# A change to a kernel

A Trainium2 kernel in raw Bass for eight cores. Each change is traced through the code before it is run; then its result is given, and at the end why.

## The inputs

From the reference program:

~~~python
D_MODEL = 1024
BATCH = 8
SEQ = 4096
DEPTH = 1
PLE_DIM = 256
D_FF = 2816
D_MIX = D_MODEL
CHUNK = 128
GM_HEADS = 4
GM_HEAD_DIM = 128
GM_WIDTH = GM_HEADS * GM_HEAD_DIM
SB_HEADS = 8
SB_HEAD_DIM = 64
SB_WIDTH = SB_HEADS * SB_HEAD_DIM
SB_BLOCK = 128
MIX_IN_WIDTH = 2 * GM_WIDTH + 3 * SB_WIDTH
EPS = 1e-6
kernel_name = "hybrid_gmlp_stickbreaking_macaron_block"
def setup_inputs(seed: int = 0) -> dict:
    key = jax.random.key(seed)
    ks = jax.random.split(key, 18)
    f32 = jnp.float32
    def nrm(k, shape, fan_in):
        return jax.random.normal(k, shape, f32) * (fan_in ** -0.5)
    def gain(k, shape):
        return jnp.ones(shape, f32) + 0.05 * jax.random.normal(k, shape, f32)
    return {
        "x": jax.random.normal(ks[0], (BATCH, SEQ, D_MODEL), f32),
        "p": jax.random.normal(ks[1], (DEPTH, BATCH, SEQ, PLE_DIM), f32),
        "ffn1_norm": gain(ks[2], (DEPTH, D_MODEL)),
        "ffn1_w_in": nrm(ks[3], (DEPTH, D_MODEL, 2 * D_FF), D_MODEL),
        "ffn1_w_out": nrm(ks[4], (DEPTH, D_FF, D_MODEL), D_FF),
        "mix_norm": gain(ks[5], (DEPTH, D_MODEL)),
        "w_mix_in": nrm(ks[6], (DEPTH, D_MODEL, MIX_IN_WIDTH), D_MODEL),
        "gmlp_v_norm": gain(ks[7], (DEPTH, GM_WIDTH)),
        "gmlp_w_s": nrm(ks[8], (DEPTH, GM_HEADS, CHUNK, CHUNK), CHUNK),
        "gmlp_b": jnp.ones((DEPTH, GM_HEADS, CHUNK), f32) + 0.1 * jax.random.normal(ks[9], (DEPTH, GM_HEADS, CHUNK), f32),
        "w_mix_out": nrm(ks[10], (DEPTH, D_MIX, D_MODEL), D_MIX),
        "ffn2_norm": gain(ks[11], (DEPTH, D_MODEL)),
        "ffn2_w_in": nrm(ks[12], (DEPTH, D_MODEL, 2 * D_FF), D_MODEL),
        "ffn2_w_out": nrm(ks[13], (DEPTH, D_FF, D_MODEL), D_FF),
        "ple_norm": gain(ks[14], (DEPTH, D_MODEL)),
        "ple_w_gate": nrm(ks[15], (DEPTH, D_MODEL, D_MODEL), D_MODEL),
        "ple_w_proj": nrm(ks[16], (DEPTH, PLE_DIM, D_MODEL), PLE_DIM),
        "final_norm": gain(ks[17], (D_MODEL,)),
    }
~~~

## The kernel

This version passes the check below. Parts that the changes do not touch are left out, as marked.

~~~python
import numpy as np
import concourse.bass as bass
import concourse.mybir as mybir
from concourse.bass_utils import run_bass_kernel_spmd
F32 = mybir.dt.float32
BF16 = mybir.dt.bfloat16
AF = mybir.ActivationFunctionType
ALU = mybir.AluOpType
D = 1024
DFF = 2816
NFF = DFF // 128
T = 512
EPS = 1e-6
RING = 12
NF = 3
NP = 4
NA = 3
NKV = 3
DELAY = 1
EARLY = 0.94
ENGS = ("pe", "act", "dve", "pool", "sp")
class Res:
    __slots__ = ("name", "w", "r")
    def __init__(self, name):
        self.name = name
        self.w = None
        self.r = {}
class Op:
    __slots__ = ("eng", "seq", "fn", "waits", "needed", "dma", "val")
class Sched:
    def __init__(self):
        self.q = {e: [] for e in ENGS}
        self.ncomp = {e: 0 for e in ENGS}
        self.obs = {e: {} for e in ENGS}
        self.dma_cnt = {}
    def op(self, eng, fn, reads=(), writes=(), dma=None, extra=()):
        o = Op()
        o.eng = eng
        o.fn = fn
        o.dma = dma
        o.needed = False
        o.val = 0
        waits = {}
        obs = self.obs[eng]
        def need(p):
            if p.dma is None:
                key = p.eng
                if p.eng == eng and eng == "pe" and dma is None:
                    return
            else:
                key = "dma:" + p.dma
            if obs.get(key, 0) >= p.seq:
                return
            cur = waits.get(key)
            if cur is None or cur.seq < p.seq:
                waits[key] = p
        for r in reads:
            if r.w is not None:
                need(r.w)
        for w in writes:
            if w.w is not None:
                need(w.w)
            for p in w.r.values():
                need(p)
        for p in extra:
            need(p)
        for key, p in waits.items():
            obs[key] = p.seq
            p.needed = True
        o.waits = list(waits.values())
        if dma is None:
            self.ncomp[eng] += 1
            o.seq = self.ncomp[eng]
            key = eng
        else:
            self.dma_cnt[dma] = self.dma_cnt.get(dma, 0) + 1
            o.seq = self.dma_cnt[dma]
            key = "dma:" + dma
        for r in reads:
            cur = r.r.get(key)
            if cur is None or cur.seq < o.seq:
                r.r[key] = o
        for w in writes:
            w.w = o
            w.r = {}
        self.q[eng].append(o)
        return o
    def emit(self, nc, block):
        sems = {e: nc.alloc_semaphore("s_" + e) for e in ENGS}
        dsems = {c: nc.alloc_semaphore("d_" + c) for c in self.dma_cnt}
# ... lines 91 to 115 left out
class Buf:
    __slots__ = ("ap", "res", "chan")
    def __init__(self, ap, res, chan=None):
        self.ap = ap
        self.res = res if isinstance(res, list) else [res]
        self.chan = chan
def f_mm(out, lhsT, rhs, start, stop, skip=False):
    if skip:
        return lambda e: e.matmul(out, lhsT, rhs, start=start, stop=stop, skip_group_check=True)
    return lambda e: e.matmul(out, lhsT, rhs, start=start, stop=stop)
def f_act(out, in_, func, bias=None, scale=None, accum_out=None):
    kw = {}
    if bias is not None:
        kw["bias"] = bias
    if scale is not None:
        kw["scale"] = scale
    if accum_out is not None:
        kw["accum_out"] = accum_out
    return lambda e: e.activation(out, in_, func, **kw)
def f_copy(out, in_):
    return lambda e: e.tensor_copy(out, in_)
def f_acopy(out, in_):
    return lambda e: e.activation(out, in_, AF.Copy)
def f_tt(out, in0, in1, op):
    return lambda e: e.tensor_tensor(out, in0, in1, op)
def f_ts(out, in0, s1, s2, op0, op1=None):
    if op1 is None:
        return lambda e: e.tensor_scalar(out, in0, s1, None, op0)
    return lambda e: e.tensor_scalar(out, in0, s1, s2, op0, op1)
def f_stt(out, in0, scalar, in1, op0, op1):
    return lambda e: e.scalar_tensor_tensor(out, in0, scalar, in1, op0, op1)
def f_scan(out, in0, in1, init, op0, op1):
    return lambda e: e.tensor_tensor_scan(out, in0, in1, init, op0, op1)
def f_dmat(out, in_):
    return lambda e: e.dma_start_transpose(out=out, in_=in_)
def f_memset(ap, v):
    return lambda e: e.memset(ap, v)
def f_dma(out, in_):
    return lambda e: e.dma_start(out=out, in_=in_)
def tile_unit_order():
# ... lines 156 to 168 left out
    for oc in range(4):
# ... lines 170 to 172 left out
    for qc in range(4):
        order.append(("mi_q", qc))
    for kc in range(4):
# ... lines 176 to 185 left out
    return order
def unit_cols(u):
    if u[0] == "out":
        return (min(u[3] * 8 + 8, NFF) - u[3] * 8) * 128
    return 1024
def build(NT, interleave_on=True):
    nc = bass.Bass("TRN2", target_bir_lowering=False)
    S_TOK = NT * T
    def din(name, shape):
        return nc.dram_tensor(name, shape, F32, kind="ExternalInput").ap()
    order = tile_unit_order()
    NU = len(order)
# ... lines 198 to 200 left out
    wpk_d = din("wpk", [NU, 128, 1024])
# ... lines 202 to 205 left out
    outT_d = nc.dram_tensor("outT", [D, S_TOK], F32, kind="ExternalOutput").ap()
    uidx = {u: i for i, u in enumerate(order)}
    wscr = nc.dram_tensor("wscr", [NU, 128, 1024], BF16).ap()
    hscr = nc.dram_tensor("hscr", [NT, D, T], F32).ap()
    kvscr = nc.dram_tensor("kvscr", [NT, 128, 4096], BF16).ap()
    off = [(nc.sbuf_base + 63) // 64 * 64]
    top = nc.sbuf_top
    def salloc(name, shape, dtype, at=None):
        esz = 4 if dtype == F32 else 2
        n = 1
        for s in shape[1:]:
            n *= s
        nbytes = n * esz
        if at is None:
            o = off[0]
            off[0] += (nbytes + 63) // 64 * 64
            assert off[0] <= top, "SBUF overflow %d > %d" % (off[0], top)
        else:
            o = at
        return nc.alloc_sbuf_tensor_at(name, shape, dtype, offset=o), o
    scanm, _ = salloc("scanm", [128, 640], BF16)
    ones_bf, _ = salloc("ones_bf", [128, 128], BF16)
    ones_bf = ones_bf[:, :]
    g32, _ = salloc("g32", [128, 40], F32)
    gvg, _ = salloc("gvg", [128, 512], F32)
    bbc, _ = salloc("bbc", [128, 4, 128], F32)
    wsT, _ = salloc("wsT", [128, 4, 128], BF16)
    ssq, _ = salloc("ssq", [128, 4], F32)
    rs1, _ = salloc("rs1", [128, 4], F32)
    junk, _ = salloc("junk", [128, 4], F32)
    biasc, _ = salloc("biasc", [128, 4], F32)
    kvcur, _ = salloc("kvcur", [128, 4, 1024], BF16)
    kvb = [salloc("kvb%d" % i, [128, 1024], BF16)[0] for i in range(NKV)]
    qT, _ = salloc("qT", [128, 4, T], BF16)
    hTb = [salloc("hT%d" % i, [128, 8, T], F32)[0] for i in range(3)]
    xnT, _ = salloc("xnT", [128, 8, T], BF16)
    mixedT, _ = salloc("mixedT", [128, 8, T], BF16)
    pT, _ = salloc("pT", [128, 2, T], BF16)
    hid, scr_off = salloc("hid", [128, NFF, T], BF16)
    efb = [salloc("ef%d" % i, [128, T], F32)[0] for i in range(2)]
    sqb = [salloc("sq%d" % i, [128, T], BF16)[0] for i in range(8)]
    rrb = [salloc("rr%d" % i, [128, T], F32)[0] for i in range(2)]
    stp = [salloc("stp%d" % i, [128, T], F32)[0] for i in range(2)]
    ring = [salloc("ring%d" % i, [128, 1024], BF16)[0] for i in range(RING)]
    Pb = [salloc("P%d" % i, [128, 2, T + 1], F32)[0] for i in range(NP)]
    Ab = [salloc("A%d" % i, [128, 2, T], BF16)[0] for i in range(NA)]
    ATb = [salloc("AT%d" % i, [128, 8, T], BF16)[0] for i in range(2)]
    fst_t = [salloc("fst%d" % i, [128, 1024], F32)[0] for i in range(NF)]
    cst = salloc("cst", [128, 768], F32, at=scr_off)[0]
    wsm = salloc("wsm", [128, 4, 128], F32, at=scr_off + 4096)[0]
    scr_res = [Res("scr%d" % i) for i in range(NFF)]
    guT = salloc("guT", [128, 4, T], BF16, at=scr_off)[0]
    guT_res = [scr_res[i] for i in range(4)]
    gvn = salloc("gvn", [128, 4, T], BF16, at=scr_off + 4096)[0]
    gvn_res = [scr_res[4 + i] for i in range(4)]
    print("SBUF used %d of %d" % (off[0], top))
    zp = [nc.alloc_psum_tensor("zp%d" % i, [128, 1024], F32) for i in range(2)]
    hbank = [nc.alloc_psum_tensor("bank%d" % i, [128, 512], F32) for i in range(4, 8)]
    banks = [zp[0][:, 0:512], zp[0][:, 512:1024], zp[1][:, 0:512], zp[1][:, 512:1024]] + [b[:, :] for b in hbank]
    bank_res = [Res("bank%d" % i) for i in range(8)]
    R_const = Res("const")
    R_g = Res("g32")
    hT_resb = [[Res("hT%d_%d" % (i, k)) for k in range(8)] for i in range(3)]
    xnT_res = [Res("xnT%d" % k) for k in range(8)]
    mixedT_res = [Res("mixedT%d" % k) for k in range(8)]
    qT_res = [Res("qT%d" % k) for k in range(4)]
    kvcur_res = [Res("kvcur%d" % k) for k in range(4)]
    kvb_res = [Res("kvb%d" % k) for k in range(NKV)]
    kvscr_res = [Res("kvscr%d" % t) for t in range(NT)]
    hscr_res = [[Res("hscr%d_%d" % (t, g)) for g in range(4)] for t in range(NT)]
    P_res = [Res("P%d" % i) for i in range(NP)]
    A_res = [Res("A%d" % i) for i in range(NA)]
    AT_res = [[Res("AT%d_%d" % (i, b)) for b in range(4)] for i in range(2)]
    pT_res = [Res("pT%d" % k) for k in range(2)]
    ef_res = [Res("ef%d" % i) for i in range(2)]
    gvt = efb[0]
    gvt_res = ef_res[0]
    sq_res = [Res("sq%d" % i) for i in range(8)]
    rr_res = [Res("rr%d" % i) for i in range(2)]
    stp_res = [Res("stp%d" % i) for i in range(2)]
    ring_res = [Res("ring%d" % i) for i in range(RING)]
    ssq_res = Res("ssq")
    rs1_res = Res("rs1")
    junk_res = Res("junk")
    misc_res = Res("misc")
    wscr_res = [Res("wscr%d" % i) for i in range(NU)]
    fst = [(fst_t[i], [Res("fst%d" % i)]) for i in range(NF)]
    cast_eng = ("dve", "pool", "act")
    class DrySched:
        def op(self, *a, **k):
            return None
    class DryRing:
        def __init__(self):
            self.stream = []
        def get(self, u):
            self.stream.append(u)
            return Buf(ring[0], ring_res[0])
        def prime(self):
            pass
    counts = {}
    def program(S, rg, dry):
        class BankPool:
            def __init__(self, ids):
                self.ids = ids
                self.i = 0
            def next(self):
                b = self.ids[self.i % len(self.ids)]
                self.i += 1
                return Buf(banks[b], bank_res[b])
        allbanks = BankPool(list(range(8)))
        pools = {}
        pools["side"] = BankPool([5, 6, 7])
        evac_i = [0]
        mode = {"inter": False}
        def evac_eng():
            evac_i[0] += 1
            if mode["inter"]:
                return "dve"
            return "act" if evac_i[0] % 2 else "dve"
        def emit_copy(eng, out, in_, reads, writes):
            if eng == "act":
                S.op("act", f_acopy(out, in_), reads=reads, writes=writes)
            else:
                S.op(eng, f_copy(out, in_), reads=reads, writes=writes)
        S.op("sp", f_dma(cst[:, :], cst_d[:, :]), writes=scr_res[0:4], dma="c0")
        S.op("sp", f_dma(g32[:, :], norms_d[:, :]), writes=[R_g], dma="c1")
        S.op("sp", f_dma(gvg[:, :], gvn_d.partition_broadcast(128)), writes=[misc_res], dma="c2")
        S.op("sp", f_dma(bbc[:, :, :].rearrange("p h t -> p (h t)"), gb_d.partition_broadcast(128)), writes=[misc_res], dma="c3")
        S.op("sp", f_dma(wsm[:, :, :], gws_d[:, :, :]), writes=scr_res[4:6], dma="c4")
        rg.prime()
        S.op("dve", f_memset(ones_bf, 1.0), writes=[R_const])
        S.op("dve", f_memset(biasc[:, 0:1], 1024.0 * EPS), writes=[R_const])
        S.op("dve", f_memset(biasc[:, 1:2], 512.0 * EPS), writes=[R_const])
        S.op("dve", f_memset(biasc[:, 2:4], 1.0), writes=[R_const])
        S.op("dve", f_copy(scanm[:, :], cst[:, 128:768]), reads=scr_res[0:4], writes=[R_const])
        S.op("dve", f_ts(g32[:, :], g32[:, :], 32.0, None, ALU.mult), reads=[R_g], writes=[R_g])
        S.op("dve", f_ts(gvg[:, :], gvg[:, :], float(np.sqrt(512.0)), None, ALU.mult), reads=[misc_res], writes=[misc_res])
        for h in range(4):
            S.op("dve", f_tt(wsT[:, h, :], wsm[:, h, :], cst[:, 0:128], ALU.mult), reads=scr_res[0:6], writes=[misc_res])
        rr_i = [0]
        def square(hb, k):
            S.op("act", f_act(sqb[k][:, :], hTb[hb][:, k, :], AF.Square), reads=[hT_resb[hb][k]], writes=[sq_res[k]])
        def warm_ln():
            S.op("act", f_act(junk[:, 0:1], biasc[:, 2:3], AF.Ln), reads=[R_const], writes=[junk_res])
        def norm_scale(bp):
            ssb = bp.next()
            r = rr_i[0] % 2
            rr_i[0] += 1
            for k in range(8):
                S.op("pe", f_mm(ssb.ap, ones_bf, sqb[k][:, :], k == 0, k == 7), reads=[sq_res[k], R_const], writes=ssb.res)
            S.op("act", f_act(rrb[r][:, :], ssb.ap, AF.Ln, bias=biasc[:, 0:1]), reads=ssb.res + [R_const], writes=[rr_res[r]])
            S.op("act", f_act(rrb[r][:, :], rrb[r][:, :], AF.Exp, scale=-0.5), reads=[rr_res[r]], writes=[rr_res[r]])
            return r
        def norm_apply(ni, hb, k, r, out, out_res):
            S.op("dve", f_stt(out, hTb[hb][:, k, :], g32[:, ni * 8 + k:ni * 8 + k + 1], rrb[r][:, :], ALU.mult, ALU.mult),
                 reads=[hT_resb[hb][k], rr_res[r], R_g], writes=[out_res])
        def norm(ni, hb, bp, r=None):
            if r is None:
                r = norm_scale(bp)
            for k in range(8):
                norm_apply(ni, hb, k, r, xnT[:, k, :], xnT_res[k])
        def proj_group(us, src, src_res, bp):
            ws = [rg.get(u) for u in us]
            bks = [bp.next() for _ in us]
# ... lines 370 to 375 left out
        def step_pending():
            if pending:
                try:
                    next(pending[0])
                except StopIteration:
                    pending.pop(0)
        def proj8(w, src, src_res, bank):
            for k in range(8):
                S.op("pe", f_mm(bank.ap, w.ap[:, k * 128:(k + 1) * 128], src[:, k, :], k == 0, k == 7),
                     reads=w.res + [src_res[k]], writes=bank.res)
        def ffn_gen(fi, ni, hb, bp, r=None):
            hT = hTb[hb]
            hT_res = hT_resb[hb]
            norm(ni, hb, bp, r)
            yield
            first = proj_group([("in", fi, 0, 0), ("in", fi, 0, 1), ("in", fi, 1, 0)], xnT, xnT_res, bp)
            yield
            for c in range(NFF):
                if c == 0:
                    bg, bu = first[0], first[1]
                else:
                    if c == 1:
                        bg = first[2]
                    else:
                        wg = rg.get(("in", fi, c, 0))
                        bg = bp.next()
                        proj8(wg, xnT, xnT_res, bg)
                        yield
                    wu = rg.get(("in", fi, c, 1))
                    bu = bp.next()
                    proj8(wu, xnT, xnT_res, bu)
                i = c % 2
                ef = efb[i][:, :]
                er = [ef_res[i]]
                S.op("act", f_act(ef, bg.ap, AF.Sigmoid), reads=bg.res, writes=er)
                S.op("dve", f_tt(ef, ef, bg.ap, ALU.mult), reads=er + bg.res, writes=er)
                S.op("dve", f_tt(hid[:, c, :], ef, bu.ap, ALU.mult), reads=er + bu.res, writes=[scr_res[c]])
                step_pending()
                yield
            while pending:
                step_pending()
            for j in range(8):
                by = bp.next()
                for piece in range(3):
                    w = rg.get(("out", fi, j, piece))
                    c0 = piece * 8
                    c1 = min(c0 + 8, NFF)
                    for c in range(c0, c1):
                        ci = c - c0
                        S.op("pe", f_mm(by.ap, w.ap[:, ci * 128:(ci + 1) * 128], hid[:, c, :], c == 0, c == NFF - 1),
                             reads=w.res + [scr_res[c]], writes=by.res)
                    if piece < 2:
                        yield
                S.op("dve", f_stt(hT[:, j, :], by.ap, 0.5, hT[:, j, :], ALU.mult, ALU.add), reads=by.res + [hT_res[j]], writes=[hT_res[j]])
                if j == 7:
                    warm_ln()
                square(hb, j)
                if j < 7:
                    yield
        def load_x(ti):
            hb = ti % 2
            for g in range(4):
                S.op("sp", f_dma(hTb[hb][:, 2 * g:2 * g + 2, :],
                                 xT_d[g * 256:(g + 1) * 256, ti * T:(ti + 1) * T].rearrange("(k p) t -> p k t", p=128)),
                     writes=[hT_resb[hb][2 * g], hT_resb[hb][2 * g + 1]], dma="x%d" % g)
        def h_pieces(ti, g):
            return hscr[ti, g * 256:(g + 1) * 256, :].rearrange("(k p) t -> p k t", p=128)
        def spill_h(ti):
            hb = ti % 2
            for g in range(4):
                S.op("sp", f_dma(h_pieces(ti, g), hTb[hb][:, 2 * g:2 * g + 2, :]),
                     reads=[hT_resb[hb][2 * g], hT_resb[hb][2 * g + 1]], writes=[hscr_res[ti][g]], dma="hs%d" % g)
        def load_h(ti, hb):
            for g in range(4):
                S.op("sp", f_dma(hTb[hb][:, 2 * g:2 * g + 2, :], h_pieces(ti, g)), reads=[hscr_res[ti][g]],
                     writes=[hT_resb[hb][2 * g], hT_resb[hb][2 * g + 1]], dma="hl%d" % g)
        def front_gen(ti, bp, r=None):
            for _ in ffn_gen(0, 0, ti % 2, bp, r):
                yield
            norm(1, ti % 2, bp)
            yield
        def run(gen):
            n = 0
            for _ in gen:
                n += 1
            return n
        def mix_front(ti, nxt):
            hb = ti % 2
            bp = allbanks
            for oc in range(4):
                w = rg.get(("mi_u", oc))
                bk = bp.next()
                proj8(w, xnT, xnT_res, bk)
                S.op("act", f_act(guT[:, oc, :], bk.ap, AF.Gelu), reads=bk.res, writes=[guT_res[oc]])
            wv = [rg.get(("mi_gv", kp)) for kp in range(4)]
            for tb in range(4):
                bk = bp.next()
                for k in range(8):
                    w = wv[k // 2]
                    S.op("pe", f_mm(bk.ap, xnT[:, k, tb * 128:(tb + 1) * 128], w.ap[:, (k % 2) * 512:(k % 2 + 1) * 512], k == 0, k == 7),
                         reads=w.res + [xnT_res[k]], writes=bk.res)
                S.op("act", f_act(gvn[:, tb, :], bk.ap, AF.Gelu), reads=bk.res, writes=[gvn_res[tb]])
                S.op("act", f_act(efb[1][:, :], gvn[:, tb, :], AF.Square, accum_out=ssq[:, tb:tb + 1]),
                     reads=[gvn_res[tb]], writes=[ef_res[1], ssq_res])
            S.op("act", f_act(rs1[:, 0:4], ssq[:, 0:4], AF.Ln, bias=biasc[:, 1:2]), reads=[ssq_res, R_const], writes=[rs1_res])
            S.op("act", f_act(rs1[:, 0:4], rs1[:, 0:4], AF.Exp, scale=-0.5), reads=[rs1_res], writes=[rs1_res])
            for tb in range(4):
                S.op("dve", f_stt(gvn[:, tb, :], gvn[:, tb, :], rs1[:, tb:tb + 1], gvg[:, :], ALU.mult, ALU.mult),
                     reads=[gvn_res[tb], rs1_res, misc_res], writes=[gvn_res[tb]])
            for qc in range(4):
                w = rg.get(("mi_q", qc))
                bk = bp.next()
                proj8(w, xnT, xnT_res, bk)
                if qc % 2:
                    S.op("act", f_act(qT[:, qc, :], bk.ap, AF.Copy, scale=0.125), reads=bk.res, writes=[qT_res[qc]])
                else:
                    S.op("dve", f_ts(qT[:, qc, :], bk.ap, 0.125, None, ALU.mult), reads=bk.res, writes=[qT_res[qc]])
            for kc in range(4):
                w = rg.get(("mi_k", kc))
                bk = bp.next()
                proj8(w, xnT, xnT_res, bk)
                emit_copy(evac_eng(), kvcur[:, kc, 0:512], bk.ap, bk.res, [kvcur_res[kc]])
            for k in range(8):
                square(nxt, k)
            pre_r.append(norm_scale(bp))
            wv = [rg.get(("mi_v", kp)) for kp in range(4)]
            for tb in range(4):
                bk = bp.next()
                for k in range(8):
                    w = wv[k // 2]
                    S.op("pe", f_mm(bk.ap, xnT[:, k, tb * 128:(tb + 1) * 128], w.ap[:, (k % 2) * 512:(k % 2 + 1) * 512], k == 0, k == 7),
                         reads=w.res + [xnT_res[k]], writes=bk.res)
                emit_copy(evac_eng(), kvcur[:, :, 512 + tb * 128:640 + tb * 128], bk.ap.rearrange("p (h d) -> p h d", h=4), bk.res, kvcur_res)
            if ti + 1 < NT:
                S.op("sp", f_dma(kvscr[ti, :, :], kvcur[:, :, :].rearrange("p h c -> p (h c)")), reads=kvcur_res, writes=[kvscr_res[ti]], dma="ks")
            for h in range(4):
                bk = bp.next()
                for tb in range(4):
                    S.op("pe", f_mm(bk.ap[:, tb * 128:(tb + 1) * 128], gvn[:, tb, h * 128:(h + 1) * 128], wsT[:, h, :], tb == 0, tb == 3),
                         reads=[gvn_res[tb], misc_res], writes=bk.res)
                for tb in range(4):
                    S.op("dve", f_tt(gvt[:, tb * 128:(tb + 1) * 128], bk.ap[:, tb * 128:(tb + 1) * 128], bbc[:, h, :], ALU.add),
                         reads=bk.res + [misc_res], writes=[gvt_res])
                S.op("dve", f_tt(mixedT[:, h, :], gvt[:, :], guT[:, h, :], ALU.mult), reads=[gvt_res, guT_res[h]], writes=[mixedT_res[h]])
        def attention_gen(ti):
            items = [(hp, c) for hp in range(4) for c in range(ti, -1, -1)]
            NI = len(items)
            N = 4 * NI
            avb = Buf(banks[4], bank_res[4])
            kvs = {}
            kvn = [0]
            old = [m for m in range(NI) if items[m][1] < ti]
            def kv_load(q):
                if q >= len(old):
                    return
                m = old[q]
                hp, c = items[m]
                i = q % NKV
                S.op("sp", f_dma(kvb[i][:, :], kvscr[c, :, hp * 1024:(hp + 1) * 1024]), reads=[kvscr_res[c]], writes=[kvb_res[i]], dma="kv%d" % i)
                kvs[m] = (kvb[i][:, :], [kvb_res[i]])
# ... lines 536 to 566 left out
            def s2(n):
# ... lines 568 to 571 left out
                P = Pb[i]
# ... lines 573 to 582 left out
            def s3(n):
                m, b = divmod(n, 4)
                w = width(n)
                A = Ab[n % NA]
                AT = ATb[m % 2]
# ... lines 588 to 594 left out
            def s4(m):
                hp, c = items[m]
                kv, kvr = kvs[m]
                AT = ATb[m % 2]
                for j in range(4):
                    t0 = j * 128 if c == ti else 0
                    for h in range(2):
                        S.op("pe", f_mm(avb.ap[h * 64:(h + 1) * 64, t0:T], kv[:, 512 + j * 128 + h * 64:512 + j * 128 + (h + 1) * 64],
                                        AT[:, 4 * h + j, t0:T], c == ti and j == 0, c == 0 and j == 3, skip=True),
                             reads=kvr + AT_res[m % 2], writes=avb.res)
                if c == 0:
                    S.op("dve", f_copy(mixedT[:, 4 + hp, :], avb.ap), reads=avb.res, writes=[mixedT_res[4 + hp]])
                if c < ti:
                    kv_load(nextq[0])
                    nextq[0] += 1
            for n in range(N + 9):
# ... lines 611 to 619 left out
                if 0 <= n - 3 < N:
                    s3(n - 3)
                if n >= 8 and n % 4 == 0 and (n - 8) // 4 < NI:
                    s4((n - 8) // 4)
                yield
        def mix_out(ti):
            hb = ti % 2
            hT = hTb[hb]
            hT_res = hT_resb[hb]
            for j in range(8):
                w = rg.get(("mo", j))
                bk = allbanks.next()
                proj8(w, mixedT, mixedT_res, bk)
                S.op("dve", f_tt(hT[:, j, :], bk.ap, hT[:, j, :], ALU.add), reads=bk.res + [hT_res[j]], writes=[hT_res[j]])
            if ti + 1 < NT:
                spill_h(ti)
        def load_p(ti):
            for kk in range(2):
                S.op("sp", f_dma(stp[kk][:, :], pT_d[kk * 128:(kk + 1) * 128, ti * T:(ti + 1) * T]), writes=[stp_res[kk]], dma="p%d" % kk)
        def ple_gen(hb, bp, after):
            hT = hTb[hb]
            hT_res = hT_resb[hb]
# ... lines 642 to 670 left out
        pre_r = []
        out_ops = []
        def final_gen(ti, hb, bp):
# ... lines 674 to 680 left out
            for g in range(4):
# ... lines 682 to 686 left out
                yield
        def back_gen(ti, hb, bp, after, r=None):
            load_p(ti)
            for _ in ffn_gen(1, 2, hb, bp, r):
                yield
            for kk in range(2):
                emit_copy("pool", pT[:, kk, :], stp[kk][:, :], [stp_res[kk]], [pT_res[kk]])
            for _ in ple_gen(hb, bp, after):
                yield
            pending.append(final_gen(ti, hb, bp))
        def interleave(key, ga, gb):
            if dry:
                na = run(ga)
                nb = run(gb)
                counts[key] = (na, nb)
                return
            na, nb = counts[key]
            mode["inter"] = True
            done_b = 0
            for i, _ in enumerate(ga):
                target = int((i + 1) * nb * EARLY / na)
                while done_b < target:
                    next(gb)
                    done_b += 1
            for _ in gb:
                pass
            mode["inter"] = False
        stages = []
        for ti in range(NT):
            st = []
            if ti + 1 < NT:
                if ti - 1 - DELAY >= 0:
                    st.append(("B", ti - 1 - DELAY, 2))
                st.append(("F", ti + 1, (ti + 1) % 2))
            else:
                for b in range(NT - 2 - DELAY, NT - 1):
                    if b >= 0:
                        st.append(("B", b, 2 if not DELAY or b == NT - 3 else NT % 2))
            stages.append(st)
        stages.append([("B", NT - 1, (NT - 1) % 2)])
        side = pools["side"]
        def dense_gen(st):
            for i, (kind, t, hb) in enumerate(st):
                if kind == "F":
                    for _ in front_gen(t, side, pre_r.pop()):
                        yield
                else:
                    if i + 1 < len(st):
                        after = st[i + 1][2]
                        if st[i + 1][0] == "F":
                            load_x(st[i + 1][1])
                    else:
                        after = None
                    for _ in back_gen(t, hb, side, after, pre_r.pop()):
                        yield
            while pending:
                step_pending()
                yield
        def prepare(st):
            kind, t, hb = st[0]
            if kind == "F":
                load_x(t)
            elif hb == 2:
                load_h(t, hb)
            if len(st) > 1 and kind == "B" and st[1][0] == "B":
                load_h(st[1][1], st[1][2])
        load_x(0)
        for k in range(8):
            square(0, k)
        run(front_gen(0, allbanks))
        for ti in range(NT):
            st = stages[ti]
            prepare(st)
            mix_front(ti, st[0][2])
            interleave(("a", ti), attention_gen(ti), dense_gen(st))
            mix_out(ti)
        for k in range(8):
            square((NT - 1) % 2, k)
        run(back_gen(NT - 1, (NT - 1) % 2, allbanks, None))
        while pending:
            step_pending()
        if not dry:
            S.op("sp", lambda e: e.nop(), extra=out_ops[-4:])
    dr = DryRing()
    program(DrySched(), dr, True)
    stream = dr.stream
    seen = set()
    first_occ = []
    for u in stream:
        first_occ.append(u not in seen)
        seen.add(u)
    conv_list = [L for L in range(len(stream)) if first_occ[L]]
    conv_pos = {L: i for i, L in enumerate(conv_list)}
    S = Sched()
    class Ring:
        def __init__(self):
            self.consumed = 0
            self.loaded = 0
            self.f32_loaded = 0
        def f32_load(self):
            i = self.f32_loaded
            if i >= len(conv_list):
                return
            uu = stream[conv_list[i]]
            ncols = unit_cols(uu)
            ft, fres = fst[i % NF]
            S.op("sp", f_dma(ft[:, 0:ncols], wpk_d[uidx[uu], :, 0:ncols]), writes=fres, dma="f%d" % (i % NF))
            self.f32_loaded += 1
        def prime(self):
            for _ in range(NF):
                self.f32_load()
        def get(self, u):
            idx = self.consumed
            assert stream[idx] == u, (stream[idx], u)
            self.consumed += 1
            lim = min(idx + RING - 4, len(stream))
            while self.loaded < lim:
                L = self.loaded
                uu = stream[L]
                ui = uidx[uu]
                ncols = unit_cols(uu)
                sl = L % RING
                if first_occ[L]:
                    i = conv_pos[L]
                    while self.f32_loaded < i + 1:
                        self.f32_load()
                    ft, fres = fst[i % NF]
                    ce = cast_eng[i % 3]
                    if ce == "act":
                        S.op("act", f_acopy(ring[sl][:, 0:ncols], ft[:, 0:ncols]), reads=fres, writes=[ring_res[sl]])
                    else:
                        S.op(ce, f_copy(ring[sl][:, 0:ncols], ft[:, 0:ncols]), reads=fres, writes=[ring_res[sl]])
                    if NT > 1:
                        S.op("sp", f_dma(wscr[ui, :, 0:ncols], ring[sl][:, 0:ncols]), reads=[ring_res[sl]], writes=[wscr_res[ui]], dma="w%d" % sl)
                    while self.f32_loaded < min(i + 1 + NF, len(conv_list)):
                        self.f32_load()
                else:
                    S.op("sp", f_dma(ring[sl][:, 0:ncols], wscr[ui, :, 0:ncols]), reads=[wscr_res[ui]], writes=[ring_res[sl]], dma="w%d" % sl)
                self.loaded += 1
            sl = idx % RING
            return Buf(ring[sl], ring_res[sl])
# ... lines 828 to 831 left out
_CACHE = {}
# ... lines 833 to 843 left out
        kind = u[0]
# ... lines 845 to 848 left out
        elif kind in ("mi_u", "mi_q", "mi_k"):
            v = byk(w["mi"], {"mi_u": 0, "mi_q": 1024, "mi_k": 1536}[kind] + u[1] * 128, 128)
        elif kind in ("mi_gv", "mi_v"):
# ... lines 852 to 860 left out
def make_in_maps(inputs, NT, cores):
    f = lambda a: np.ascontiguousarray(np.asarray(a, dtype=np.float32))
    S_TOK = NT * T
# ... lines 864 to 894 left out
def kernel(**inputs):
    NT = 8
    if NT not in _CACHE:
# ... lines 898 to 900 left out
    res = run_bass_kernel_spmd(nc, in_maps, core_ids=list(range(8)))
# ... lines 902 to 904 left out
~~~

## The check

Each version is built for the chip and then run in the instruction-level simulator with its race detector on. The run must end, and the outputs must be finite and agree with the reference within bounds. A version can fail by a data race, a semaphore race, a deadlock, NaN or inf, wrong values, a read of memory that it has not written, or a refusal by the build. The simulator fills memory that was never written with NaN and refuses most reads of bytes that still belong to an earlier tile.

## Change 1, to the kernel above

~~~diff
--- before.py
+++ after.py
@@ -12,11 +12,9 @@
 T = 512
 EPS = 1e-6
 RING = 12
-NF = 3
 NP = 4
 NA = 3
 NKV = 3
-DELAY = 1
 EARLY = 0.94
 ENGS = ("pe", "act", "dve", "pool", "sp")
 class Res:
@@ -236,10 +234,11 @@
     biasc, _ = salloc("biasc", [128, 4], F32)
     kvcur, _ = salloc("kvcur", [128, 4, 1024], BF16)
     kvb = [salloc("kvb%d" % i, [128, 1024], BF16)[0] for i in range(NKV)]
-    qT, _ = salloc("qT", [128, 4, T], BF16)
+    qTb = [salloc("qT%d" % i, [128, 4, T], BF16)[0] for i in range(2)]
     hTb = [salloc("hT%d" % i, [128, 8, T], F32)[0] for i in range(3)]
     xnT, _ = salloc("xnT", [128, 8, T], BF16)
-    mixedT, _ = salloc("mixedT", [128, 8, T], BF16)
+    gmo = [salloc("gmo%d" % i, [128, 4, T], BF16)[0] for i in range(2)]
+    sbo, _ = salloc("sbo", [128, 4, T], BF16)
     pT, _ = salloc("pT", [128, 2, T], BF16)
     hid, scr_off = salloc("hid", [128, NFF, T], BF16)
     efb = [salloc("ef%d" % i, [128, T], F32)[0] for i in range(2)]
@@ -250,7 +249,6 @@
     Pb = [salloc("P%d" % i, [128, 2, T + 1], F32)[0] for i in range(NP)]
     Ab = [salloc("A%d" % i, [128, 2, T], BF16)[0] for i in range(NA)]
     ATb = [salloc("AT%d" % i, [128, 8, T], BF16)[0] for i in range(2)]
-    fst_t = [salloc("fst%d" % i, [128, 1024], F32)[0] for i in range(NF)]
     cst = salloc("cst", [128, 768], F32, at=scr_off)[0]
     wsm = salloc("wsm", [128, 4, 128], F32, at=scr_off + 4096)[0]
     scr_res = [Res("scr%d" % i) for i in range(NFF)]
@@ -267,8 +265,9 @@
     R_g = Res("g32")
     hT_resb = [[Res("hT%d_%d" % (i, k)) for k in range(8)] for i in range(3)]
     xnT_res = [Res("xnT%d" % k) for k in range(8)]
-    mixedT_res = [Res("mixedT%d" % k) for k in range(8)]
-    qT_res = [Res("qT%d" % k) for k in range(4)]
+    gmo_res = [[Res("gmo%d_%d" % (i, k)) for k in range(4)] for i in range(2)]
+    sbo_res = [Res("sbo%d" % k) for k in range(4)]
+    qTb_res = [[Res("qT%d_%d" % (i, k)) for k in range(4)] for i in range(2)]
     kvcur_res = [Res("kvcur%d" % k) for k in range(4)]
     kvb_res = [Res("kvb%d" % k) for k in range(NKV)]
     kvscr_res = [Res("kvscr%d" % t) for t in range(NT)]
@@ -278,8 +277,6 @@
     AT_res = [[Res("AT%d_%d" % (i, b)) for b in range(4)] for i in range(2)]
     pT_res = [Res("pT%d" % k) for k in range(2)]
     ef_res = [Res("ef%d" % i) for i in range(2)]
-    gvt = efb[0]
-    gvt_res = ef_res[0]
     sq_res = [Res("sq%d" % i) for i in range(8)]
     rr_res = [Res("rr%d" % i) for i in range(2)]
     stp_res = [Res("stp%d" % i) for i in range(2)]
@@ -289,8 +286,6 @@
     junk_res = Res("junk")
     misc_res = Res("misc")
     wscr_res = [Res("wscr%d" % i) for i in range(NU)]
-    fst = [(fst_t[i], [Res("fst%d" % i)]) for i in range(NF)]
-    cast_eng = ("dve", "pool", "act")
     class DrySched:
         def op(self, *a, **k):
             return None
@@ -300,8 +295,6 @@
         def get(self, u):
             self.stream.append(u)
             return Buf(ring[0], ring_res[0])
-        def prime(self):
-            pass
     counts = {}
     def program(S, rg, dry):
         class BankPool:
@@ -315,13 +308,6 @@
         allbanks = BankPool(list(range(8)))
         pools = {}
         pools["side"] = BankPool([5, 6, 7])
-        evac_i = [0]
-        mode = {"inter": False}
-        def evac_eng():
-            evac_i[0] += 1
-            if mode["inter"]:
-                return "dve"
-            return "act" if evac_i[0] % 2 else "dve"
         def emit_copy(eng, out, in_, reads, writes):
             if eng == "act":
                 S.op("act", f_acopy(out, in_), reads=reads, writes=writes)
@@ -332,10 +318,9 @@
         S.op("sp", f_dma(gvg[:, :], gvn_d.partition_broadcast(128)), writes=[misc_res], dma="c2")
         S.op("sp", f_dma(bbc[:, :, :].rearrange("p h t -> p (h t)"), gb_d.partition_broadcast(128)), writes=[misc_res], dma="c3")
         S.op("sp", f_dma(wsm[:, :, :], gws_d[:, :, :]), writes=scr_res[4:6], dma="c4")
-        rg.prime()
         S.op("dve", f_memset(ones_bf, 1.0), writes=[R_const])
         S.op("dve", f_memset(biasc[:, 0:1], 1024.0 * EPS), writes=[R_const])
-        S.op("dve", f_memset(biasc[:, 1:2], 512.0 * EPS), writes=[R_const])
+        S.op("dve", f_memset(biasc[:, 1:2], 2048.0 * EPS), writes=[R_const])
         S.op("dve", f_memset(biasc[:, 2:4], 1.0), writes=[R_const])
         S.op("dve", f_copy(scanm[:, :], cst[:, 128:768]), reads=scr_res[0:4], writes=[R_const])
         S.op("dve", f_ts(g32[:, :], g32[:, :], 32.0, None, ALU.mult), reads=[R_g], writes=[R_g])
@@ -432,41 +417,49 @@
                 square(hb, j)
                 if j < 7:
                     yield
+        def hbuf(t):
+            return 0 if t == 0 else 1 if t % 2 else 2
         def load_x(ti):
-            hb = ti % 2
+            hb = hbuf(ti)
             for g in range(4):
                 S.op("sp", f_dma(hTb[hb][:, 2 * g:2 * g + 2, :],
                                  xT_d[g * 256:(g + 1) * 256, ti * T:(ti + 1) * T].rearrange("(k p) t -> p k t", p=128)),
-                     writes=[hT_resb[hb][2 * g], hT_resb[hb][2 * g + 1]], dma="x%d" % g)
+                     writes=[hT_resb[hb][2 * g], hT_resb[hb][2 * g + 1]], dma="x%d_%d" % (hb, g))
         def h_pieces(ti, g):
             return hscr[ti, g * 256:(g + 1) * 256, :].rearrange("(k p) t -> p k t", p=128)
         def spill_h(ti):
-            hb = ti % 2
+            hb = hbuf(ti)
             for g in range(4):
                 S.op("sp", f_dma(h_pieces(ti, g), hTb[hb][:, 2 * g:2 * g + 2, :]),
-                     reads=[hT_resb[hb][2 * g], hT_resb[hb][2 * g + 1]], writes=[hscr_res[ti][g]], dma="hs%d" % g)
+                     reads=[hT_resb[hb][2 * g], hT_resb[hb][2 * g + 1]], writes=[hscr_res[ti][g]], dma="hs%d_%d" % (hb, g))
         def load_h(ti, hb):
             for g in range(4):
                 S.op("sp", f_dma(hTb[hb][:, 2 * g:2 * g + 2, :], h_pieces(ti, g)), reads=[hscr_res[ti][g]],
-                     writes=[hT_resb[hb][2 * g], hT_resb[hb][2 * g + 1]], dma="hl%d" % g)
+                     writes=[hT_resb[hb][2 * g], hT_resb[hb][2 * g + 1]], dma="hl%d_%d" % (hb, g))
         def front_gen(ti, bp, r=None):
-            for _ in ffn_gen(0, 0, ti % 2, bp, r):
-                yield
-            norm(1, ti % 2, bp)
+            for _ in ffn_gen(0, 0, hbuf(ti), bp, r):
+                yield
+            norm(1, hbuf(ti), bp)
             yield
         def run(gen):
             n = 0
             for _ in gen:
                 n += 1
             return n
-        def mix_front(ti, nxt):
-            hb = ti % 2
-            bp = allbanks
+        def gelu2(out, bk, i, writes):
+            ef = efb[i][:, :]
+            er = [ef_res[i]]
+            S.op("act", f_act(ef, bk.ap, AF.Erf, scale=float(np.sqrt(0.5))), reads=bk.res, writes=er)
+            S.op("dve", f_stt(out, ef, 1.0, bk.ap, ALU.add, ALU.mult), reads=er + bk.res, writes=writes)
+        def mix_front_gen(ti, nxt, bp):
+            qT = qTb[ti % 2]
+            qT_res = qTb_res[ti % 2]
             for oc in range(4):
                 w = rg.get(("mi_u", oc))
                 bk = bp.next()
                 proj8(w, xnT, xnT_res, bk)
-                S.op("act", f_act(guT[:, oc, :], bk.ap, AF.Gelu), reads=bk.res, writes=[guT_res[oc]])
+                gelu2(guT[:, oc, :], bk, oc % 2, [guT_res[oc]])
+                yield
             wv = [rg.get(("mi_gv", kp)) for kp in range(4)]
             for tb in range(4):
                 bk = bp.next()
@@ -474,30 +467,31 @@
                     w = wv[k // 2]
                     S.op("pe", f_mm(bk.ap, xnT[:, k, tb * 128:(tb + 1) * 128], w.ap[:, (k % 2) * 512:(k % 2 + 1) * 512], k == 0, k == 7),
                          reads=w.res + [xnT_res[k]], writes=bk.res)
-                S.op("act", f_act(gvn[:, tb, :], bk.ap, AF.Gelu), reads=bk.res, writes=[gvn_res[tb]])
-                S.op("act", f_act(efb[1][:, :], gvn[:, tb, :], AF.Square, accum_out=ssq[:, tb:tb + 1]),
-                     reads=[gvn_res[tb]], writes=[ef_res[1], ssq_res])
-            S.op("act", f_act(rs1[:, 0:4], ssq[:, 0:4], AF.Ln, bias=biasc[:, 1:2]), reads=[ssq_res, R_const], writes=[rs1_res])
-            S.op("act", f_act(rs1[:, 0:4], rs1[:, 0:4], AF.Exp, scale=-0.5), reads=[rs1_res], writes=[rs1_res])
-            for tb in range(4):
-                S.op("dve", f_stt(gvn[:, tb, :], gvn[:, tb, :], rs1[:, tb:tb + 1], gvg[:, :], ALU.mult, ALU.mult),
-                     reads=[gvn_res[tb], rs1_res, misc_res], writes=[gvn_res[tb]])
+                gelu2(gvn[:, tb, :], bk, tb % 2, [gvn_res[tb]])
+                S.op("act", f_act(efb[tb % 2][:, :], gvn[:, tb, :], AF.Square, accum_out=ssq[:, tb:tb + 1]),
+                     reads=[gvn_res[tb]], writes=[ef_res[tb % 2], ssq_res])
+                yield
             for qc in range(4):
                 w = rg.get(("mi_q", qc))
                 bk = bp.next()
                 proj8(w, xnT, xnT_res, bk)
-                if qc % 2:
-                    S.op("act", f_act(qT[:, qc, :], bk.ap, AF.Copy, scale=0.125), reads=bk.res, writes=[qT_res[qc]])
-                else:
-                    S.op("dve", f_ts(qT[:, qc, :], bk.ap, 0.125, None, ALU.mult), reads=bk.res, writes=[qT_res[qc]])
+                S.op("act", f_act(qT[:, qc, :], bk.ap, AF.Copy, scale=0.125), reads=bk.res, writes=[qT_res[qc]])
+                square(nxt, 2 * qc)
+                square(nxt, 2 * qc + 1)
+                yield
+            S.op("act", f_act(rs1[:, 0:4], ssq[:, 0:4], AF.Ln, bias=biasc[:, 1:2]), reads=[ssq_res, R_const], writes=[rs1_res])
+            S.op("act", f_act(rs1[:, 0:4], rs1[:, 0:4], AF.Exp, scale=-0.5), reads=[rs1_res], writes=[rs1_res])
+            pre_r.append(norm_scale(bp))
+            for tb in range(4):
+                S.op("dve", f_stt(gvn[:, tb, :], gvn[:, tb, :], rs1[:, tb:tb + 1], gvg[:, :], ALU.mult, ALU.mult),
+                     reads=[gvn_res[tb], rs1_res, misc_res], writes=[gvn_res[tb]])
+            yield
             for kc in range(4):
                 w = rg.get(("mi_k", kc))
                 bk = bp.next()
                 proj8(w, xnT, xnT_res, bk)
-                emit_copy(evac_eng(), kvcur[:, kc, 0:512], bk.ap, bk.res, [kvcur_res[kc]])
-            for k in range(8):
-                square(nxt, k)
-            pre_r.append(norm_scale(bp))
+                emit_copy("act", kvcur[:, kc, 0:512], bk.ap, bk.res, [kvcur_res[kc]])
+                yield
             wv = [rg.get(("mi_v", kp)) for kp in range(4)]
             for tb in range(4):
                 bk = bp.next()
@@ -505,7 +499,8 @@
                     w = wv[k // 2]
                     S.op("pe", f_mm(bk.ap, xnT[:, k, tb * 128:(tb + 1) * 128], w.ap[:, (k % 2) * 512:(k % 2 + 1) * 512], k == 0, k == 7),
                          reads=w.res + [xnT_res[k]], writes=bk.res)
-                emit_copy(evac_eng(), kvcur[:, :, 512 + tb * 128:640 + tb * 128], bk.ap.rearrange("p (h d) -> p h d", h=4), bk.res, kvcur_res)
+                emit_copy("act", kvcur[:, :, 512 + tb * 128:640 + tb * 128], bk.ap.rearrange("p (h d) -> p h d", h=4), bk.res, kvcur_res)
+                yield
             if ti + 1 < NT:
                 S.op("sp", f_dma(kvscr[ti, :, :], kvcur[:, :, :].rearrange("p h c -> p (h c)")), reads=kvcur_res, writes=[kvscr_res[ti]], dma="ks")
             for h in range(4):
@@ -513,11 +508,16 @@
                 for tb in range(4):
                     S.op("pe", f_mm(bk.ap[:, tb * 128:(tb + 1) * 128], gvn[:, tb, h * 128:(h + 1) * 128], wsT[:, h, :], tb == 0, tb == 3),
                          reads=[gvn_res[tb], misc_res], writes=bk.res)
-                for tb in range(4):
-                    S.op("dve", f_tt(gvt[:, tb * 128:(tb + 1) * 128], bk.ap[:, tb * 128:(tb + 1) * 128], bbc[:, h, :], ALU.add),
-                         reads=bk.res + [misc_res], writes=[gvt_res])
-                S.op("dve", f_tt(mixedT[:, h, :], gvt[:, :], guT[:, h, :], ALU.mult), reads=[gvt_res, guT_res[h]], writes=[mixedT_res[h]])
+                ef = efb[h % 2]
+                S.op("dve", f_tt(ef[:, :].rearrange("p (b t) -> p b t", b=4), bk.ap.rearrange("p (b t) -> p b t", b=4),
+                                 bbc[:, h:h + 1, :].broadcast_to([128, 4, 128]), ALU.add),
+                     reads=bk.res + [misc_res], writes=[ef_res[h % 2]])
+                S.op("dve", f_stt(gmo[ti % 2][:, h, :], ef[:, :], 0.5, guT[:, h, :], ALU.mult, ALU.mult),
+                     reads=[ef_res[h % 2], guT_res[h]], writes=[gmo_res[ti % 2][h]])
+                yield
         def attention_gen(ti):
+            qT = qTb[ti % 2]
+            qT_res = qTb_res[ti % 2]
             items = [(hp, c) for hp in range(4) for c in range(ti, -1, -1)]
             NI = len(items)
             N = 4 * NI
@@ -603,7 +603,7 @@
                                         AT[:, 4 * h + j, t0:T], c == ti and j == 0, c == 0 and j == 3, skip=True),
                              reads=kvr + AT_res[m % 2], writes=avb.res)
                 if c == 0:
-                    S.op("dve", f_copy(mixedT[:, 4 + hp, :], avb.ap), reads=avb.res, writes=[mixedT_res[4 + hp]])
+                    S.op("dve", f_copy(sbo[:, hp, :], avb.ap), reads=avb.res, writes=[sbo_res[hp]])
                 if c < ti:
                     kv_load(nextq[0])
                     nextq[0] += 1
@@ -623,13 +623,16 @@
                     s4((n - 8) // 4)
                 yield
         def mix_out(ti):
-            hb = ti % 2
+            hb = hbuf(ti)
             hT = hTb[hb]
             hT_res = hT_resb[hb]
             for j in range(8):
                 w = rg.get(("mo", j))
                 bk = allbanks.next()
-                proj8(w, mixedT, mixedT_res, bk)
+                for k in range(8):
+                    src = gmo[ti % 2][:, k, :] if k < 4 else sbo[:, k - 4, :]
+                    res = gmo_res[ti % 2][k] if k < 4 else sbo_res[k - 4]
+                    S.op("pe", f_mm(bk.ap, w.ap[:, k * 128:(k + 1) * 128], src, k == 0, k == 7), reads=w.res + [res], writes=bk.res)
                 S.op("dve", f_tt(hT[:, j, :], bk.ap, hT[:, j, :], ALU.add), reads=bk.res + [hT_res[j]], writes=[hT_res[j]])
             if ti + 1 < NT:
                 spill_h(ti)
@@ -701,7 +704,6 @@
                 counts[key] = (na, nb)
                 return
             na, nb = counts[key]
-            mode["inter"] = True
             done_b = 0
             for i, _ in enumerate(ga):
                 target = int((i + 1) * nb * EARLY / na)
@@ -710,59 +712,57 @@
                     done_b += 1
             for _ in gb:
                 pass
-            mode["inter"] = False
         stages = []
         for ti in range(NT):
             st = []
             if ti + 1 < NT:
-                if ti - 1 - DELAY >= 0:
-                    st.append(("B", ti - 1 - DELAY, 2))
-                st.append(("F", ti + 1, (ti + 1) % 2))
+                if ti >= 2:
+                    st.append(("B", ti - 2, 0))
+                st.append(("F", ti + 1, hbuf(ti + 1)))
             else:
-                for b in range(NT - 2 - DELAY, NT - 1):
-                    if b >= 0:
-                        st.append(("B", b, 2 if not DELAY or b == NT - 3 else NT % 2))
+                st.append(("B", NT - 3, 0))
+                st.append(("B", NT - 2, hbuf(NT - 2)))
             stages.append(st)
-        stages.append([("B", NT - 1, (NT - 1) % 2)])
         side = pools["side"]
-        def dense_gen(st):
+        def load_stage(stage):
+            kind, t, hb = stage
+            if kind == "F":
+                load_x(t)
+            else:
+                load_h(t, hb)
+        def dense_gen(ti):
+            st = stages[ti]
             for i, (kind, t, hb) in enumerate(st):
                 if kind == "F":
                     for _ in front_gen(t, side, pre_r.pop()):
                         yield
                 else:
+                    after = None
                     if i + 1 < len(st):
                         after = st[i + 1][2]
-                        if st[i + 1][0] == "F":
-                            load_x(st[i + 1][1])
-                    else:
-                        after = None
+                        load_stage(st[i + 1])
                     for _ in back_gen(t, hb, side, after, pre_r.pop()):
                         yield
+            if ti + 1 < NT:
+                load_stage(stages[ti + 1][0])
+                for _ in mix_front_gen(ti + 1, stages[ti + 1][0][2], side):
+                    yield
             while pending:
                 step_pending()
                 yield
-        def prepare(st):
-            kind, t, hb = st[0]
-            if kind == "F":
-                load_x(t)
-            elif hb == 2:
-                load_h(t, hb)
-            if len(st) > 1 and kind == "B" and st[1][0] == "B":
-                load_h(st[1][1], st[1][2])
         load_x(0)
         for k in range(8):
             square(0, k)
+        load_x(1)
         run(front_gen(0, allbanks))
+        run(mix_front_gen(0, hbuf(1), allbanks))
         for ti in range(NT):
-            st = stages[ti]
-            prepare(st)
-            mix_front(ti, st[0][2])
-            interleave(("a", ti), attention_gen(ti), dense_gen(st))
+            interleave(("a", ti), attention_gen(ti), dense_gen(ti))
             mix_out(ti)
+        last = hbuf(NT - 1)
         for k in range(8):
-            square((NT - 1) % 2, k)
-        run(back_gen(NT - 1, (NT - 1) % 2, allbanks, None))
+            square(last, k)
+        run(back_gen(NT - 1, last, allbanks, None))
         while pending:
             step_pending()
         if not dry:
@@ -775,26 +775,11 @@
     for u in stream:
         first_occ.append(u not in seen)
         seen.add(u)
-    conv_list = [L for L in range(len(stream)) if first_occ[L]]
-    conv_pos = {L: i for i, L in enumerate(conv_list)}
     S = Sched()
     class Ring:
         def __init__(self):
             self.consumed = 0
             self.loaded = 0
-            self.f32_loaded = 0
-        def f32_load(self):
-            i = self.f32_loaded
-            if i >= len(conv_list):
-                return
-            uu = stream[conv_list[i]]
-            ncols = unit_cols(uu)
-            ft, fres = fst[i % NF]
-            S.op("sp", f_dma(ft[:, 0:ncols], wpk_d[uidx[uu], :, 0:ncols]), writes=fres, dma="f%d" % (i % NF))
-            self.f32_loaded += 1
-        def prime(self):
-            for _ in range(NF):
-                self.f32_load()
         def get(self, u):
             idx = self.consumed
             assert stream[idx] == u, (stream[idx], u)
@@ -807,19 +792,9 @@
                 ncols = unit_cols(uu)
                 sl = L % RING
                 if first_occ[L]:
-                    i = conv_pos[L]
-                    while self.f32_loaded < i + 1:
-                        self.f32_load()
-                    ft, fres = fst[i % NF]
-                    ce = cast_eng[i % 3]
-                    if ce == "act":
-                        S.op("act", f_acopy(ring[sl][:, 0:ncols], ft[:, 0:ncols]), reads=fres, writes=[ring_res[sl]])
-                    else:
-                        S.op(ce, f_copy(ring[sl][:, 0:ncols], ft[:, 0:ncols]), reads=fres, writes=[ring_res[sl]])
+                    S.op("pool", f_dma(ring[sl][:, 0:ncols], wpk_d[ui, :, 0:ncols]), writes=[ring_res[sl]], dma="g%d" % sl)
                     if NT > 1:
                         S.op("sp", f_dma(wscr[ui, :, 0:ncols], ring[sl][:, 0:ncols]), reads=[ring_res[sl]], writes=[wscr_res[ui]], dma="w%d" % sl)
-                    while self.f32_loaded < min(i + 1 + NF, len(conv_list)):
-                        self.f32_load()
                 else:
                     S.op("sp", f_dma(ring[sl][:, 0:ncols], wscr[ui, :, 0:ncols]), reads=[wscr_res[ui]], writes=[ring_res[sl]], dma="w%d" % sl)
                 self.loaded += 1
~~~

### Trace

1. Hunks in order.
- Constants `NF` and `DELAY` are removed.
- `qT` becomes `qTb[2]`; `mixedT` becomes `gmo[2]` plus `sbo`; `fst_t`, `gvt` and `cast_eng` go, and the Res lists follow.
- `evac_eng`, `mode` and `prime` are removed; `biasc[:, 1:2]` becomes 2048·EPS.
- `hbuf(t)` picks the hT buffer; DMA channels `x`, `hs`, `hl` get an `hb` suffix.
- `gelu2` (Erf on ACT, stt on DVE through `efb`); `mix_front` becomes a generator with a bank pool argument, writing `qTb`, `kvcur`, `gmo`.
- `attention_gen` reads `qTb[ti % 2]` and writes `sbo`.
- `mix_out` reads `gmo` and `sbo`.
- New stages; `dense_gen(ti)` now runs `mix_front_gen(ti + 1)` interleaved with `attention_gen(ti)`.
- The ring loads weights with a casting DMA on `pool`, channels `g0..g11`.

2. Space and semaphores. SBUF: qT +4 KiB, gmo and sbo are 12 KiB against 8 KiB (+4), fst −12 KiB; net −4 KiB. DMA channels: `x` for hb 0, 1, 2 gives 12; `hs` 12; `hl` for hb 0 and 2 gives 8; `g` 12; `w` 12; with c, ks, kv, p, the transposes and outputs the total is near 80, against the 256 on the core, of which some are reserved. Room remains on both counts.

3. Casting DMA. `f_dma(ring[sl] (bf16), wpk_d (f32))` is issued on `pool`. The Trainium skill, "DMA: Bandwidth & Descriptors", ties a cast during DMA to the GpSimd queue, which is the queue used. Channel `g%d % sl` is per slot, and `writes=[ring_res[sl]]` waits for the earlier writer and readers, so one DMA is in flight per channel. The `wscr` store reads `ring_res[sl]` and waits on the `g` DMA. How `emit` handles DMAs on `pool` is left out.

4. Arithmetic. `(erf(x/√2) + 1)·x` is 2·gelu(x). For gvn the sum of squares is 4×, so the bias becomes 4·512·EPS = 2048·EPS, and the normalised value is unchanged: 2g/√(4s+2048ε) = g/√(s+512ε). guT carries a factor 2, removed by `0.5` in the `gmo` stt. Each DVE op has at most one PSUM input. The broadcast `bbc[:, h:h+1, :]` has step 0 on a later dim of a source, within the partition. The scaling is consistent.

5. hT buffers, NT = 8: hbuf = 0,1,2,1,2,1,2,1. Stages: 0: F1(1); 1: F2(2); 2: B0(0), F3(1); 3: B1(0), F4(2); 6: B4(0), F7(1); 7: B5(0), B6(2).
- ti=0: after F1, `load_x(2)` into buffer 2; tile 0 stays in 0 until `mix_out(0)` spills it. Distinct.
- ti=1: after F2, `load_h(0, 0)`; `spill_h(0)` was issued at the end of trip 0, and `hscr_res` plus `hT_resb` order it. `mix_out(1)` works on buffer 1.
- ti=2: `load_x(3)` into 1 after `spill_h(1)`; tile 2 sits in 2. Then `load_h(1, 0)` into buffer 0.
- ti=7: `load_h(6, 2)` after `spill_h(6)`, issued since 7 < 8. Tile 7 stays in 1.

6. Does `load_h(1, 0)` overwrite buffer 0 before `final_gen(0, 0)` is done? `back_gen` appends it to `pending`; F3's `ffn_gen` has `while pending: step_pending()` before its output loop, which drains it before `load_stage(stages[3][0])`. Closed by that loop.

7. `pre_r` and `rrb`. Each `mix_front_gen` appends one r, popped by the first stage of the next `dense_gen`; `rr_i` does not advance between them in printed lines. Second stages pop what `ple_gen` appends (left out). The squares `square(nxt, ·)` come after `norm(1, ...)` has consumed `sqb`, ordered by `sq_res`. Banks 5 to 7 in `mix_front_gen`: each bank is evacuated before the next `bp.next()`, and `bank_res` orders reuse. `qTb` and `gmo` alternate by parity; `sbo` is written in attention(ti) and read in `mix_out(ti)`, before attention(ti+1).

8. `kvcur` stays single. Writers: `emit_copy("act", kvcur[:, kc, 0:512], ...)` and `kvcur[:, :, 512 + tb*128:...]`, now for tile ti+1 during attention(ti). Readers: items with `c == ti`. `old` holds only `items[m][1] < ti`, so `kv_load` never serves the diagonal items; their `kvs[m]` is set in lines 536 to 566, left out. The last tile is never stored to `kvscr` (`if ti + 1 < NT`), and `kvcur` is shaped [128, 4, 1024] like a `kvb` slice per hp, so the printed lines leave `kvcur[:, hp, :]` as the source. The diff does not touch those lines. Is a diagonal item of tile ti traced after tile ti+1 writes `kvcur`?

9. Counts. na = N + 9 = 16(ti+1) + 9. `ffn_gen` yields: 2 + 1 + 1 + 20·2 + (8·2 + 7) = 67; `front_gen` 68; `mix_front_gen` 4+4+4+1+4+4+4 = 25. For ti = 0, nb = 93, na = 25, rate 93·0.94/25 = 3.497 dense steps per attention step. K copy kc lies in dense step 68 + 13 + 1 + kc = 82..85; V copies in steps 86..89.
- Targets: i=22 gives 80, i=23 gives 83, i=24 gives 87. So K copies 0, 1 follow attention step n=23; the first V copy (step 86) follows n=24.
- Attention reads: score matmuls for item 3 start near n=12..15; `s4(m)` runs at n = 8+4m, so `s4(3)` at n=20. All precede step 82.
In trip 0 the last `kvcur` read is traced before the first write, and `kvcur_res` gives the write-after-read wait, provided the left-out lines list it as a read.

10. ti = 1: na = 41, nb = 93, rate 2.13. Step 82 arrives at i+1 = 39, n=38. Diagonal items are m = 0, 2, 4, 6; `s4(6)` at n=32. Earlier than the write. For ti = 2: na = 57, nb ≈ 93 + 67 + ple yields, at least 160; the K copies start at nb − 11, fraction about 0.93, divided by 0.94 gives n ≈ 56. The last diagonal item is m = 9, `s4` at n=44. For ti = 6: m = 21, n=92 of 121, while the writes come at n ≈ 120. The suspicion of step 8 closes on the `EARLY` arithmetic. The dry-run counts hold for the real run, since the yields do not depend on the interleave.

11. `kvscr`. Tile ti+1 is stored at dense step 90 of trip ti, read by `kv_load` from attention(ti+2), through `kvscr_res`. Tile 0 is stored in the prologue. Channel `ks`: the next store waits on fresh `kvcur` writes, which waited on the previous store. One in flight.

12. Aliases. `guT` and `gvn` sit on `hid` chunks 0..7 (1024 bytes each) with `scr_res`; `mix_front_gen` follows F in the same generator, and the next `ffn_gen` follows the `gmo` ops. In the prologue, `cst` and `wsm` are consumed first. Ring order: attention calls no `rg.get` in printed lines, so the dry stream matches; the `wv` lists hold 4 slots while loads run at most `RING - 4` ahead. All waits point backward in trace order, so no cycle forms.

13. Weighing. No fault follows from the printed lines. The riskiest access is the ACT copy into `kvcur` during attention(ti); the `target` line places it after `s4` of the last diagonal item on every trip computed, with `kvcur_res` ordering it. Remaining exposure lies in unseen code: `emit` for Pool DMAs, Erf support, `ple_gen`. The forecast is a pass.

Verdict before the run: it passes the check (chance of passing: 70 in 100).

### Result

The version passed the check.

## Why change 1 passed

A near version failed with a semaphore race:

~~~text
SemaphoreRace: Activation (I-18674) waits for semaphore $110 d_x0 >= 16, which can be met by SP (I-32359) (incremented it to 16) and also by SP (I-32363) (incremented it to 32): on hardware the wait may pass after either.
~~~

From that version to this one:

~~~diff
--- before.py
+++ after.py
@@ -425,5 +425,5 @@
                 S.op("sp", f_dma(hTb[hb][:, 2 * g:2 * g + 2, :],
                                  xT_d[g * 256:(g + 1) * 256, ti * T:(ti + 1) * T].rearrange("(k p) t -> p k t", p=128)),
-                     writes=[hT_resb[hb][2 * g], hT_resb[hb][2 * g + 1]], dma="x%d" % g)
+                     writes=[hT_resb[hb][2 * g], hT_resb[hb][2 * g + 1]], dma="x%d_%d" % (hb, g))
         def h_pieces(ti, g):
             return hscr[ti, g * 256:(g + 1) * 256, :].rearrange("(k p) t -> p k t", p=128)
@@ -432,9 +432,9 @@
             for g in range(4):
                 S.op("sp", f_dma(h_pieces(ti, g), hTb[hb][:, 2 * g:2 * g + 2, :]),
-                     reads=[hT_resb[hb][2 * g], hT_resb[hb][2 * g + 1]], writes=[hscr_res[ti][g]], dma="hs%d" % g)
+                     reads=[hT_resb[hb][2 * g], hT_resb[hb][2 * g + 1]], writes=[hscr_res[ti][g]], dma="hs%d_%d" % (hb, g))
         def load_h(ti, hb):
             for g in range(4):
                 S.op("sp", f_dma(hTb[hb][:, 2 * g:2 * g + 2, :], h_pieces(ti, g)), reads=[hscr_res[ti][g]],
-                     writes=[hT_resb[hb][2 * g], hT_resb[hb][2 * g + 1]], dma="hl%d" % g)
+                     writes=[hT_resb[hb][2 * g], hT_resb[hb][2 * g + 1]], dma="hl%d_%d" % (hb, g))
         def front_gen(ti, bp, r=None):
             for _ in ffn_gen(0, 0, hbuf(ti), bp, r):
~~~

`Sched.op` orders the `x`, `hs` and `hl` DMAs only through the `Res` they read or write, while `emit` gives one semaphore per channel name (`"d_" + c`). A channel is safe if each DMA on it is issued after the one before has landed, which a shared resource ensures when each of them writes it or something else writes it in between.

The change adds `load_x(1)` right after `load_x(0)` and the `square(0, k)` loop. Tile 0 goes to `hTb[0]`, tile 1 to `hTb[1]`; neither has an earlier user, so SP issues both loads without a wait. With `dma="x%d" % g` both increment `d_x0`. The message shows this: Activation waits for `d_x0 >= 16`, met by I-32359 (to 16) or I-32363 (to 32). These are group 0 of the two loads, the first two DMAs on that channel and four SP instructions apart, as `load_x` issues four; the waiter is `square(0, 0)`, the first Activation op that reads `hT_resb[0][0]`.

The rule is in the Trainium skill, "DMA: Bandwidth & Descriptors": two DMAs in flight on one semaphore can fill the count before the first has landed, so each in-flight slot needs its own. The message agrees.

`dma="x%d_%d" % (hb, g)` keeps it right: each channel serves one buffer, and every load on it writes the same `hT_resb[hb]` pair, so it waits for the previous one. In the original kernel, `load_x(1)` stood in `prepare`, after `front_gen(0)` and its ring DMAs, which likely left SP past the first load.

The trace in hindsight. The forecast was right, but the trace never tested the access that mattered: `load_x(1)` beside `load_x(0)` in the prologue. Steps 1 and 2 listed and counted the `hb` suffix without asking what it orders.

Step 11 is false in one place: "dense step 90 of trip ti" holds for trips 0 and 1 only, since from trip 2 a back stage comes first and the store falls at step nb − 3, at least 157; its conclusion stands. Its "read by `kv_load` from attention(ti+2)" holds as first reader, and step 2's "`hl` for hb 0 and 2 gives 8" and the yield counts 67, 68, 25, 93 recount correctly.

Steps 8 to 10, on `kvcur`, rested on left-out lines of `attention_gen`; steps 3 and 7 on `emit` and `ple_gen`. The pass settles Erf, the Pool casting DMA and the `kvcur` timing for the simulator, not for the chip.

To carry over. When a change adds or moves a DMA earlier in a kernel whose scheduler keeps one semaphore per channel name, check that some wait holds each DMA on that channel until the one before has landed, as a shared resource does when each of them writes it or something else writes it in between, or that no wait counts the earlier one without the later; loads into different buffers that can be in flight together and are waited for separately need different channels.
